# A change to a kernel

A Trainium2 kernel in Tile. Each change is traced through the code before it is run; then its result is given, and at the end why.

## The inputs

From the reference program:

~~~python
D_MODEL = 1024
BATCH = 1
SEQ = 1024
DEPTH = 1
A_HEADS = 4
A_HEAD_DIM = 64
A_WIDTH = A_HEADS * A_HEAD_DIM
IDX_HEADS = 4
IDX_DIM = 64
TOPK_MAX = 256
B_GROUPS = 4
B_WIDTH = 256
B_GROUP_DIM = B_WIDTH // B_GROUPS
CHUNK = 128
C_HEADS = 4
C_HEAD_DIM = 32
C_V_DIM = 2 * C_HEAD_DIM
C_WIDTH = C_HEADS * C_V_DIM
N_BRANCH = 3
D_FF = 4 * D_MODEL
Q_BLOCK = 128
EPS = 1e-6
NEG = -1e30
IN_SIZES = (
    A_WIDTH, A_WIDTH, A_WIDTH,
    IDX_HEADS * IDX_DIM, IDX_DIM, IDX_HEADS,
    2 * B_WIDTH,
    C_HEADS * 2 * C_HEAD_DIM,
    C_HEADS * 2 * C_HEAD_DIM,
    C_WIDTH,
    N_BRANCH * D_MODEL,
)
N_IN = sum(IN_SIZES)
kernel_name = "hybrid_dsa_gmlp_diffattn_gated"
_first_inputs = setup_inputs
_narrow_inputs = setup_inputs
~~~

The reference program's inputs, by name, type and shape:

~~~text
x: float32 [1, 1024, 1024]
attn_norm_g: float32 [1, 1024]
w_in: float32 [1, 1024, 5444]
idx_k_norm_g: float32 [1, 64]
idx_k_norm_b: float32 [1, 64]
sgu_norm_g: float32 [1, 256]
sgu_norm_b: float32 [1, 256]
sgu_w_s: float32 [1, 4, 128, 128]
sgu_b_s: float32 [1, 4, 128]
diff_lambda: float32 [1, 4, 32]
diff_subln_g: float32 [1, 64]
w_branch_a: float32 [1, 256, 1024]
w_branch_b: float32 [1, 256, 1024]
w_branch_c: float32 [1, 256, 1024]
w_out: float32 [1, 1024, 1024]
mlp_norm_g: float32 [1, 1024]
w_ff1: float32 [1, 1024, 4096]
w_ff2: float32 [1, 4096, 1024]
final_norm_g: float32 [1024]
~~~

## The kernel

This version passes the check below. Parts that the changes do not touch are left out, as marked.

~~~python
import math
from contextlib import ExitStack
import concourse.bass as bass
import concourse.tile as tile
from concourse import mybir
from concourse.masks import make_identity
# ... lines 7 to 12 stand in the diff
P = 128
S = 1024
D = 1024
NT = S // P
KC = D // P
# ... lines 18 to 25 left out
O_AQ, O_AK, O_AV, O_IQ, O_IK, O_B, O_CQ, O_CK, O_CV, O_G = (
    0, 256, 512, 768, 1024, 1092, 1604, 1860, 2116, 2372)
IKW = 68
def trunk_kernel(tc, x, attn_g, w_in, ikg, ikb, sgug, sgub, sguw, sgubs, dlam, dsub,
                 wba, wbb, wbc, w_out, mlp_g, w_ff1, w_ff2, fin_g, out):
    nc = tc.nc
    x, w_in, sguw, sgubs, dlam = x[0], w_in[0], sguw[0], sgubs[0], dlam[0]
    w_br = {"a": wba[0], "b": wbb[0], "c": wbc[0]}
    w_out, w_ff1, w_ff2, out = w_out[0], w_ff1[0], w_ff2[0], out[0]
    with ExitStack() as top:
        cst = top.enter_context(tc.tile_pool(name="cst", bufs=1, reuse_waits="tile"))
        bigctx = top.enter_context(ExitStack())
# ... lines 38 to 49 stand in the diff
            br, bh, bl = bufs
            shape = [P, kc, nb]
            sz = "%d" % (kc * nb)
            raw = pool.tile(shape, F32, name="wr", tag="wr" + sz, bufs=br)
            dma(raw, src[k0:k0 + kc * P, c0:c0 + nb].rearrange("(k p) n -> p k n", p=P))
            H = pool.tile(shape, F32R, name="wh", tag="wh" + sz, bufs=bh)
            L = pool.tile(shape, F32R, name="wl", tag="wl" + sz, bufs=bl)
            nc.scalar.copy(H, raw)
            nc.gpsimd.tensor_tensor(L, raw, hi(H), op=ALU.subtract)
            return H, L
        def mm(ps, pairs):
            n = len(pairs)
            for i, (st, mv) in enumerate(pairs):
                nc.tensor.matmul(ps, st, mv, start=(i == 0), stop=(i == n - 1))
        def split_pairs(chunks):
            pairs = []
# ... lines 66 to 72 stand in the diff
        nc.vector.memset(nhalf, -0.5)
        def rstd_of(ms, shape, name):
            r = small(shape, name)
            nc.gpsimd.tensor_tensor(r, ms, nhalf[:, 0:shape[1]], op=ALU.pow)
# ... lines 77 to 84 left out
        def to_T(hn, i, TH, TL, tpool):
            half, c = divmod(i, 4)
            for cg in range(2):
                tp = tpool.tile([P, 4, P], F32, name="tp", tag="tp")
                for k in range(4):
                    nc.tensor.transpose(tp[:, k, :], hn[:, (4 * cg + k) * P:(4 * cg + k + 1) * P], ident)
                dH = TH[half][:, 4 * cg:4 * cg + 4, c * P:(c + 1) * P]
                dL = TL[half][:, 4 * cg:4 * cg + 4, c * P:(c + 1) * P]
                nc.scalar.copy(dH, tp)
                nc.vector.tensor_tensor(dL, tp, hi(dH), op=ALU.subtract)
        def big_pair(name):
# ... lines 96 to 124 stand in the diff
                return load_slab(wp, w_in, 0, c0, 8, P, W1)
            xts = []
            g_bc = stk("g_bc", F32)
            for i in range(NT):
                xt = ebuf("xt") if i % 2 == 0 else ebuf("xt")
                dma(xt, x[i * P:(i + 1) * P, :])
# ... lines 131 to 177 stand in the diff
                nc.vector.bn_stats(st6, ikn[:, i, :])
                nc.vector.bn_aggr(mv[:, i, :], st6)
                store_v(ps, "c", i)
            cm = p1.tile([P, 2 * S], BF16, name="cm")
# ... lines 182 to 189 stand in the diff
            sb_bc = p1.tile([P, 256], F32, name="sb_bc")
            dma(sg_bc, sgug[0].partition_broadcast(P))
            dma(sb_bc, sgub[0].partition_broadcast(P))
            subg = p1.tile([P, 1], F32, name="subg")
# ... lines 194 to 202 stand in the diff
            for i in range(NT):
                nc.vector.tensor_scalar(ikn[:, i, :], ikn[:, i, :], mv[:, i, 0:1], ikrs[:, i:i + 1],
                                        op0=ALU.subtract, op1=ALU.mult)
            nc.vector.tensor_tensor(ikn, ikn, ikg_bc.unsqueeze(1).to_broadcast([P, NT, 64]), op=ALU.mult)
            nc.vector.tensor_tensor(ikn, ikn, ikb_bc.unsqueeze(1).to_broadcast([P, NT, 64]), op=ALU.add)
            KS1 = stk("iKH")
            KS2 = stk("iKL")
            for g in range(2):
                tp = pst.tile([P, 4, P], F32, name="tp", tag="tp")
# ... lines 212 to 218 left out
            def new_scr(name):
                return [[dram.tile([P, S], F32, name="%s%d%d" % (name, j, l)) for l in range(2)] for j in range(2)]
            def proj_T(c0, scr, lo0=0):
                for jt in range(2):
                    w_ = load_st(c0 + jt * P)
                    for half in range(2):
                        lo = lo0 if half == 0 else 0
# ... lines 226 to 233 stand in the diff
                        dma(scr[jt][0][:, cs], hi(H[:, 0:w]))
                        dma(scr[jt][1][:, cs], hi(L[:, 0:w]))
                        yield
# ... lines 237 to 247 left out
            def cmask(i, n):
                return cm[:, S - P * i:S - P * i + n]
            def index_head(h):
                j, r = divmod(h, 2)
                Q = stk("iQ")
                dma(hi(Q[0:64, 256:S]), iq_s[j][0][r * 64:(r + 1) * 64, 256:S])
# ... lines 254 to 267 stand in the diff
                index_head(h)
            pr = small([P, 2, 32], "lpr", 1)
            nc.vector.tensor_tensor(pr[:, 0, :], lq[:, 0, :], lq[:, 1, :], op=ALU.mult)
            nc.vector.tensor_tensor(pr[:, 1, :], lq[:, 2, :], lq[:, 3, :], op=ALU.mult)
# ... lines 272 to 277 left out
            M = {}
            NQ = len(QT)
            ON_ACT = (7, 4, 3)
            thr = p1.tile([P, NQ], F32, name="selthr")
            def to_float(K, tag):
                t = small([P, NQ], "selt", 2, I32)
                f = small([P, NQ], tag, 2, I32)
# ... lines 285 to 290 stand in the diff
                K = small([P, NQ], "selK", 1, I32)
                nc.vector.memset(K, INT_MIN)
                for b in range(31, -1, -1):
                    cand = small([P, NQ], "selc", 2, I32)
                    if b == 31:
                        nc.vector.memset(cand, 0)
                    else:
                        nc.vector.tensor_scalar(cand, K, 1 << b, None, op0=ALU.bitwise_or)
# ... lines 299 to 305 stand in the diff
                                                 accum_out=cnt[:, a:a + 1])
                        else:
                            nc.vector.tensor_scalar(junk[:, 0:P * (i + 1)], sc[i], th, None,
                                                    op0=ALU.is_lt, op1=ALU.add, accum_out=cnt[:, a:a + 1])
# ... lines 310 to 313 left out
                lo = small([P, NQ], "sello", 1, I32)
                hi_ = small([P, NQ], "selhi", 1, I32)
                K1 = small([P, NQ], "selK1", 1, I32)
# ... lines 317 to 323 left out
                nc.vector.tensor_scalar(hi_, hi_, 16, None, op0=ALU.logical_shift_left)
                nc.vector.tensor_tensor(K1, hi_, lo, op=ALU.bitwise_or)
                f1 = to_float(K1, "self")
                cnt = small([P, NQ], "selcnt", 2)
# ... lines 328 to 334 stand in the diff
                nc.vector.tensor_scalar(ge, cnt, float(TOPK), None, op0=ALU.is_ge)
# ... lines 336 to 356 stand in the diff
            def pv_pair(Pt, j, V, finish):
                O = pso.tile([P, 256], F32, name="O", tag="O")
                last = 2 * j + 1
                for m_ in range(j + 1):
                    blocks = [(kt, q) for kt in (2 * m_, 2 * m_ + 1) for q in range(2) if kt <= 2 * j + q]
                    w = len(blocks) * P
                    tp = pst.tile([P, 4, P], F32, name="tp", tag="tp")
                    order = sorted(range(len(blocks)), key=lambda b: -blocks[b][1])
                    def tr(b):
                        kt, q = blocks[b]
                        return nc.tensor.transpose(tp[:, b, :], Pt[q][:, kt * P:(kt + 1) * P], ident)
                    first = tr(order[0])
                    with tc.issue_after(first.ins):
# ... lines 370 to 377 stand in the diff
                        a = 0 if kt == 2 * m_ else 256
                        q0 = P if kt == last else 0
# ... lines 380 to 399 stand in the diff
                for h in range(4):
                    Qs, Ks = [], []
                    for sub in range(2):
                        hs = 2 * h + sub
                        j, r = divmod(hs, 4)
                        Q, Kk = stk("cQ"), stk("cK")
# ... lines 406 to 412 left out
                    for j in range(4):
                        Pt, r1s = [], []
                        for q in range(2):
                            i = 2 * j + q
# ... lines 417 to 428 stand in the diff
                            cc = small([P, 1], "ccc")
                            nc.vector.reciprocal(r1, s1)
                            nc.vector.reciprocal(r2, s2_)
                            nc.vector.scalar_tensor_tensor(cc, s1, neglam, r2, op0=ALU.mult, op1=ALU.mult)
                            nc.vector.scalar_tensor_tensor(E1[:, 0:n], E2[:, 0:n], cc, E1[:, 0:n],
                                                           op0=ALU.mult, op1=ALU.add)
                            Pt.append(E1)
                            r1s.append(r1)
# ... lines 437 to 461 stand in the diff
                                                axis=mybir.AxisListType.X, op=ALU.add)
                        ms = small([P, 4], "oms")
# ... lines 464 to 510 stand in the diff
                    ve = small([P, 1], "veb")
                    nc.vector.bn_stats(st6, gv)
# ... lines 513 to 515 left out
                    nc.vector.tensor_scalar(gv, gv, mv_[:, 0:1], r, op0=ALU.subtract, op1=ALU.mult)
                    nc.gpsimd.tensor_tensor(gv, gv, sg_bc, op=ALU.mult)
# ... lines 518 to 529 stand in the diff
                        ps = mmps()
# ... lines 531 to 585 stand in the diff
                    rs = slice(r * 64, r * 64 + 64)
                    Q, K1, K2 = stk("aQ"), stk("aK1"), stk("aK2")
                    dma(hi(Q[0:64, :]), aq_s[jq][0][rs, :])
# ... lines 589 to 593 left out
                    dma(hi(V), vscr["a"][h].rearrange("p k e -> p (k e)"))
                    for j in range(4):
                        Pt = []
# ... lines 597 to 626 stand in the diff
                        return False
                return True
            def run_all(g):
                while next(g, 0) is None:
                    pass
            sel = selection()
# ... lines 633 to 639 stand in the diff
                more = next(ca, 0) is None
                next(sel, 0)
                next(fill, 0)
                k += 1
# ... lines 644 to 679 stand in the diff
                return psm.tile([P, 512], F32, name="mm2", tag="mm2")
            x3 = [p2.tile([P, D], F32, name="x3_%d" % i) for i in range(NT)]
            h2 = [p2.tile([P, 8, 512], F32R, name="h2H%d" % i) for i in range(2)]
# ... lines 683 to 687 left out
            def wo_pairs(i, slab, k0):
                half, c = divmod(i, 4)
                cs = slice(c * P, (c + 1) * P)
# ... lines 691 to 717 left out
            fp = ph.enter_context(tc.tile_pool(name="fp", bufs=1, reuse_waits="tile", side="right"))
            FG = 4
            NG = D_FF // (FG * P)
            WF = (3, 5, 5)
# ... lines 722 to 760 left out
def kernel(**inputs):
# ... lines 762 to 768 left out
    for name in _INS:
        a = _np.ascontiguousarray(inputs[name])
        arrays[f"in_{name}_dram"] = a
        args.append(nc.dram_tensor(f"in_{name}_dram", a.shape, _mybir.dt.from_np(a.dtype), kind="ExternalInput").ap())
# ... lines 773 to 779 stand in the diff
~~~

## The check

Each version is built for the chip and then run in the instruction-level simulator with its race detector on. The run must end, and the outputs must be finite and agree with the reference within bounds. A version can fail by a data race, a semaphore race, a deadlock, NaN or inf, wrong values, a read of memory that it has not written, or a refusal by the build. The simulator fills memory that was never written with NaN and refuses most reads of bytes that still belong to an earlier tile. Tile gives a tile its slot at its first write; tiles of one tag take their slots in the order in which the code first writes them, while other ready work may be reordered; a deadlock over slots is found when the kernel is built.

## Change 1, to the kernel above

~~~diff
--- before.py
+++ after.py
@@ -7,6 +7,7 @@
 F32 = mybir.dt.float32
 F32R = mybir.dt.float32r
 BF16 = mybir.dt.bfloat16
+F16 = mybir.dt.float16
 I32 = mybir.dt.int32
 AF = mybir.ActivationFunctionType
 ALU = mybir.AluOpType
@@ -38,12 +39,12 @@
         big = bigctx.enter_context(tc.tile_pool(name="big", bufs=4, reuse_waits="tile", side="right"))
         wpctx = bigctx.enter_context(ExitStack())
         wp = wpctx.enter_context(tc.tile_pool(name="wp", bufs=1, reuse_waits="tile", side="right"))
-        sm = top.enter_context(tc.tile_pool(name="sm", bufs=1, reuse_waits="tile"))
         dram = top.enter_context(tc.tile_pool(name="dram", bufs=1, space=bass.MemoryType.DRAM))
         def dma(dst, src):
             nc.sync.dma_start(dst, src)
+        spool = [None]
         def small(shape, name, bufs=4, dtype=F32):
-            return sm.tile(shape, dtype, name=name, tag=name, bufs=bufs)
+            return spool[0].tile(shape, dtype, name=name, tag=name, bufs=bufs)
         def hi(t):
             return t.bitcast(F32)
         def load_slab(pool, src, k0, c0, kc, nb, bufs):
@@ -66,7 +67,7 @@
             for sh, sl, mh, ml in chunks:
                 pairs += [(sh, mh), (sh, ml), (sl, mh)]
             return pairs
-        W1 = (2, 2, 2)
+        W1 = (2, 3, 3)
         ident = cst.tile([P, P], F32, name="ident")
         make_identity(nc, ident)
         nhalf = cst.tile([P, 8], F32, name="nhalf")
@@ -96,29 +97,42 @@
             Hs = [big.tile([P, 8, 512], F32R, name=name + "H", tag="big") for _ in range(2)]
             Ls = [big.tile([P, 8, 512], F32R, name=name + "L", tag="big") for _ in range(2)]
             return Hs, Ls
-        m_b = [dram.tile([P, S], F32, name="m_b%d" % j) for j in range(8)]
-        t_g = {z: [dram.tile([P, S], F32, name="t_%s%d" % (z, j)) for j in range(8)] for z in "ac"}
+        t_g = {z: [dram.tile([P, S], F32, name="t_%s%d" % (z, j)) for j in range(8)] for z in "abc"}
+        y_s = {z: [[dram.tile([P, S], F32, name="y_%s%d%d" % (z, l, c)) for c in range(2)] for l in range(2)]
+               for z in "abc"}
         hH, hL = big_pair("h")
         with ExitStack() as ph:
             p1 = ph.enter_context(tc.tile_pool(name="p1", bufs=1, reuse_waits="tile"))
+            spool[0] = p1
             psm = ph.enter_context(tc.tile_pool(name="psm", bufs=3, space=bass.MemoryType.PSUM))
-            pss = ph.enter_context(tc.tile_pool(name="pss", bufs=1, space=bass.MemoryType.PSUM))
+            pss = ph.enter_context(tc.tile_pool(name="pss", bufs=2, space=bass.MemoryType.PSUM))
             pst = ph.enter_context(tc.tile_pool(name="pst", bufs=2, space=bass.MemoryType.PSUM))
             pso = ph.enter_context(tc.tile_pool(name="pso", bufs=1, space=bass.MemoryType.PSUM))
             def stk(name, dtype=F32R):
                 return p1.tile([P, S], dtype, name=name, tag="stk", bufs=6)
-            NE = 3
+            NE = 4
             def ebuf(name, dtype=F32):
                 return p1.tile([P, S], dtype, name=name, tag="E", bufs=NE)
-            def s2(name, shape=(P, 512), dtype=F32):
-                return p1.tile(list(shape), dtype, name=name, tag="s2", bufs=8)
+            def eu(name, dtype=F32):
+                return p1.tile([P, 1088], dtype, name=name, tag="Eu", bufs=2)
+            def ring(tag, bufs, n, dt=F32):
+                def f(name, shape=(P, n), dtype=dt):
+                    return p1.tile(list(shape), dtype, name=name, tag=tag, bufs=bufs)
+                return f
+            st2 = ring("st", 4, 512)
+            g1 = ring("g", 4, 256)
+            pt = ring("pt", 4, 512, F32R)
+            oa = ring("oa", 7, 256)
+            sja = ring("sja", 1, S, BF16)
+            sjd = ring("sjd", 1, S, BF16)
+            sjp = ring("sjp", 1, S, F16)
             YW = 2176
             def ybuf(name, dtype=F32R):
-                return p1.tile([P, YW], dtype, name=name, tag="y", bufs=4)
-            def yT_tiles(name):
-                return [ybuf(name + s)[:, 0:2 * S].rearrange("p (c n) -> p c n", c=2) for s in ("H", "L")]
+                return p1.tile([P, YW], dtype, name=name, tag="y", bufs=2)
             def mmps():
                 return psm.tile([P, 512], F32, name="mm", tag="mm")
+            def spsum():
+                return pss.tile([P, 512], F32, name="S", tag="S")
             def load_cols(c0):
                 return [load_slab(wp, w_in, 512 * i, c0, 4, 256, W1) for i in range(2)]
             def load_st(c0):
@@ -131,47 +145,54 @@
                 xts.append(xt)
                 if i == 0:
                     dma(g_bc, attn_g[0].partition_broadcast(P))
-                    cvk = []
+                    cv_parts = []
+                    for alloc, k0, kn in ((ybuf, 0, 6), (eu, 6, 2)):
+                        pair = [alloc(nm, F32R)[:, 0:kn * 324].rearrange("p (k n) -> p k n", k=kn)
+                                for nm in ("cvH", "cvL")]
+                        cv_parts.append((k0, kn, pair))
                     for s in range(2):
-                        raw = wp.tile([P, 4, 256], F32, name="wr", tag="wr1024", bufs=2)
+                        raw = wp.tile([P, 4, 256], F32, name="wr", tag="wr1024", bufs=W1[0])
                         dma(raw, w_in[512 * s:512 * s + 512, O_CV:O_CV + 256].rearrange("(k p) n -> p k n", p=P))
-                        raw2 = s2("rik", (P, 4, IKW))
+                        raw2 = st2("rik", (P, 4, IKW))
                         dma(raw2, w_in[512 * s:512 * s + 512, O_IK:O_IK + IKW].rearrange("(k p) n -> p k n", p=P))
-                        H = ybuf("cvH")[:, 0:1296].rearrange("p (k n) -> p k n", k=4)
-                        L = ybuf("cvL")[:, 0:1296].rearrange("p (k n) -> p k n", k=4)
-                        for src, lo, hi_ in ((raw, 0, 256), (raw2, 256, 324)):
-                            nc.scalar.copy(H[:, :, lo:hi_], src)
-                            nc.gpsimd.tensor_tensor(L[:, :, lo:hi_], src, hi(H[:, :, lo:hi_]), op=ALU.subtract)
-                        cvk.append((H, L))
+                        for k0, kn, (H, L) in cv_parts:
+                            a, b = max(k0, 4 * s), min(k0 + kn, 4 * s + 4)
+                            if a >= b:
+                                continue
+                            for src, lo, hi_ in ((raw, 0, 256), (raw2, 256, 324)):
+                                sv = src[:, a - 4 * s:b - 4 * s, :]
+                                dH, dL = H[:, a - k0:b - k0, lo:hi_], L[:, a - k0:b - k0, lo:hi_]
+                                nc.scalar.copy(dH, sv)
+                                nc.gpsimd.tensor_tensor(dL, sv, hi(dH), op=ALU.subtract)
+                    cvk = {k: (H[:, k - k0, :], L[:, k - k0, :]) for k0, kn, (H, L) in cv_parts
+                           for k in range(k0, k0 + kn)}
                 junk = stk("junk", F32)
                 rms_apply(xt, g_bc, xt, junk)
                 to_T(xt, i, hH, hL, pst)
-            def tok_chunks(i, slabs, n0=0, n1=256):
+            def cols(slabs):
+                return {k: (slabs[k // 4][0][:, k % 4, :], slabs[k // 4][1][:, k % 4, :]) for k in range(KC)}
+            def tok_chunks(i, ws):
                 half, c = divmod(i, 4)
-                ch = []
-                for k in range(KC):
-                    H, L = slabs[k // 4]
-                    ch.append((hH[half][:, k, c * P:(c + 1) * P], hL[half][:, k, c * P:(c + 1) * P],
-                               H[:, k % 4, n0:n1], L[:, k % 4, n0:n1]))
-                return ch
+                cs = slice(c * P, (c + 1) * P)
+                return [(hH[half][:, k, cs], hL[half][:, k, cs]) + ws[k] for k in range(KC)]
             def tr_chunks(half, w, lo=0):
                 H, L = w
                 return [(H[:, k, :], L[:, k, :], hH[half][:, k, lo:512], hL[half][:, k, lo:512])
                         for k in range(KC)]
             vscr = {"c": dram.tile([4, P, 8, P], F32, name="cvs"), "a": dram.tile([4, P, 8, P], F32, name="avs")}
             def store_v(ps, key, i):
-                vt = s2("vt", (P, 4, 2, 64), F32R)
+                vt = st2("vt", (P, 4, 2, 64), F32R)
                 pv = ps[:, 0:256].rearrange("p (h e) -> p h e", h=4)
                 nc.scalar.copy(vt[:, :, 0, :], pv)
                 nc.vector.tensor_tensor(vt[:, :, 1, :], pv, hi(vt[:, :, 0, :]), op=ALU.subtract)
                 dma(vscr[key].rearrange("h p k e -> p h k e")[:, :, i, :],
                     hi(vt).rearrange("p h l e -> p h (l e)"))
-            ikn = s2("ikn", (P, NT, 64))
+            ikn = sja("ikn", (P, NT, 64), F32)
             wh_sc = p1.tile([P, NT, 4], F32, name="wh_sc")
             mv = p1.tile([P, NT, 2], F32, name="ikmv")
             for i in range(NT):
                 ps = mmps()
-                mm(ps[:, 0:324], split_pairs(tok_chunks(i, cvk, 0, 324)))
+                mm(ps[:, 0:324], split_pairs(tok_chunks(i, cvk)))
                 nc.vector.tensor_copy(ikn[:, i, :], ps[:, 256:320])
                 nc.vector.tensor_copy(wh_sc[:, i, :], ps[:, 320:324])
                 st6 = small([P, 6], "st6")
@@ -182,8 +203,8 @@
             nc.gpsimd.memset(cm, 0.0)
             nc.gpsimd.affine_select(out=cm, in_=cm, compare_op=ALU.is_ge, fill=NEG, base=S,
                                     pattern=[[-1, 2 * S]], channel_multiplier=1)
-            ikg_bc = p1.tile([P, 64], F32, name="ikg_bc")
-            ikb_bc = p1.tile([P, 64], F32, name="ikb_bc")
+            early = sjd("early", (P, 512), F32)
+            ikg_bc, ikb_bc = early[:, 0:64], early[:, 64:128]
             dma(ikg_bc, ikg[0].partition_broadcast(P))
             dma(ikb_bc, ikb[0].partition_broadcast(P))
             sg_bc = p1.tile([P, 256], F32, name="sg_bc")
@@ -194,9 +215,24 @@
             dma(subg[0:64, :], dsub[0].unsqueeze(1))
             dma(subg[64:128, :], dsub[0].unsqueeze(1))
             nc.vector.tensor_scalar(subg, subg, 1.0 - LAM_INIT, None, op0=ALU.mult)
-            lq = p1.tile([P, 4, 32], F32, name="lq")
-            dma(lq.rearrange("p a b -> p (a b)"), dlam.rearrange("a b -> (a b)").partition_broadcast(P))
+            lq = early[:, 128:256].rearrange("p (a b) -> p a b", a=4)
+            dma(early[:, 128:256], dlam.rearrange("a b -> (a b)").partition_broadcast(P))
             neglam = p1.tile([P, 1], F32, name="neglam")
+            wl = st2("wsl", (P, 4, P))
+            dma(wl, sguw.rearrange("g t s -> t g s"))
+            nc.gpsimd.affine_select(out=wl, in_=wl, compare_op=ALU.is_ge, fill=0.0, base=0,
+                                    pattern=[[0, 4], [-1, P]], channel_multiplier=1)
+            wT = p1.tile([P, 4, P], F32, name="wsT")
+            tp = pst.tile([P, 4, P], F32, name="tp", tag="tp")
+            for g in range(4):
+                nc.tensor.transpose(tp[:, g, :], wl[:, g, :], ident)
+            nc.scalar.copy(wT, tp)
+            bsl = small([4, P], "bsl", 1)
+            dma(bsl, sgubs)
+            bsT = p1.tile([P, 4], F32, name="bsT")
+            tp = pst.tile([P, 4, P], F32, name="tp", tag="tp")
+            nc.tensor.transpose(tp[:, 0, 0:4], bsl, ident[0:4, 0:4])
+            nc.scalar.copy(bsT, tp[:, 0, 0:4])
             ikr = small([P, NT], "ikr", 1)
             nc.vector.tensor_scalar(ikr, mv[:, :, 1], EPS, None, op0=ALU.add)
             ikrs = rstd_of(ikr, [P, NT], "ikrs")
@@ -226,8 +262,8 @@
                         w = 512 - lo
                         ps = mmps()
                         mm(ps[:, 0:w], split_pairs(tr_chunks(half, w_, lo)))
-                        H = s2("stH", (P, 512), F32R)
-                        L = s2("stL", (P, 512), F32R)
+                        H = st2("stH", (P, 512), F32R)
+                        L = st2("stL", (P, 512), F32R)
                         nc.scalar.copy(H[:, 0:w], ps[:, 0:w])
                         nc.vector.tensor_tensor(L[:, 0:w], ps[:, 0:w], hi(H[:, 0:w]), op=ALU.subtract)
                         cs = slice(half * 512 + lo, half * 512 + 512)
@@ -254,14 +290,13 @@
                 dma(hi(Q[64:128, 256:S]), iq_s[j][1][r * 64:(r + 1) * 64, 256:S])
                 for i in QT:
                     n = P * (i + 1)
-                    ps = pss.tile([P, S], F32, name="S", tag="S")
+                    r_ = ebuf("ir")
                     for a in range(0, n, 512):
                         b = min(n, a + 512)
-                        nc.tensor.matmul(ps[:, a:b], Q[:, i * P:(i + 1) * P], KS1[:, a:b], start=True, stop=False)
-                        nc.tensor.matmul(ps[:, a:b], Q[0:64, i * P:(i + 1) * P], KS2[0:64, a:b],
-                                         start=False, stop=True)
-                    r_ = ebuf("ir")
-                    nc.scalar.activation(r_[:, 0:n], ps[:, 0:n], AF.Relu, scale=0.0625)
+                        ps = spsum()[:, 0:b - a]
+                        nc.tensor.matmul(ps, Q[:, i * P:(i + 1) * P], KS1[:, a:b], start=True, stop=False)
+                        nc.tensor.matmul(ps, Q[0:64, i * P:(i + 1) * P], KS2[0:64, a:b], start=False, stop=True)
+                        nc.scalar.activation(r_[:, a:b], ps, AF.Relu, scale=0.0625)
                     nc.vector.scalar_tensor_tensor(sc[i], r_[:, 0:n], wh_sc[:, i, h:h + 1],
                                                    cmask(i, n) if h == 0 else sc[i], op0=ALU.mult, op1=ALU.add)
             for h in range(4):
@@ -285,6 +320,8 @@
                 nc.vector.tensor_scalar(t, K, 31, INT_MAX, op0=ALU.arith_shift_right, op1=ALU.bitwise_and)
                 nc.vector.tensor_tensor(f, K, t, op=ALU.bitwise_xor)
                 return f
+            def sjunk(i):
+                return (sja if i in ON_ACT else sjd)("junk")
             def selection():
                 for a, i in enumerate(QT):
                     nc.vector.memset(thr[:, a:a + 1], float(P * (i + 1) - TOPK * (2 if i in ON_ACT else 1)))
@@ -299,7 +336,7 @@
                     f = to_float(cand, "self")
                     cnt = small([P, NQ], "selcnt", 2)
                     for a, i in enumerate(QT):
-                        junk = s2("selj", (P, S), BF16)
+                        junk = sjunk(i)
                         th = f[:, a:a + 1].bitcast(F32)
                         if i in ON_ACT:
                             nc.scalar.activation(junk[:, 0:P * (i + 1)], sc[i], AF.Sign, bias=th, scale=-1.0,
@@ -328,7 +365,7 @@
                 nc.vector.memset(cnt, 0.0)
                 for a, i in enumerate(QT):
                     if i in ON_ACT:
-                        junk = s2("selj", (P, S), BF16)
+                        junk = sjunk(None)
                         nc.vector.tensor_scalar(junk[:, 0:P * (i + 1)], sc[i], f1[:, a:a + 1].bitcast(F32), None,
                                                 op0=ALU.is_ge, op1=ALU.add, accum_out=cnt[:, a:a + 1])
                 ge = small([P, NQ], "selge", 2, I32)
@@ -336,21 +373,25 @@
                 nc.vector.copy_predicated(K, ge, K1)
                 yield
                 tau = to_float(K, "tau")
+                ms_ = [eu("M%d" % k) for k in range(2)]
+                mplace = {6: (ms_[0], 0), 5: (ms_[0], 896), 3: (ms_[0], 1664),
+                          7: (ms_[1], 0), 4: (ms_[1], 1024), 2: (ms_[1], 1664)}
                 for a, i in enumerate(QT):
                     n = P * (i + 1)
                     th = tau[:, a:a + 1].bitcast(F32)
-                    gt = s2("selj", (P, S), BF16)[:, 0:n]
-                    eq = s2("seleq", (P, S), BF16)[:, 0:n]
+                    gt = sja("selgt")[:, 0:n]
+                    eq = sjd("seleq")[:, 0:n]
                     cg = small([P, 1], "selcg", 2)
                     need = small([P, 1], "selneed", 2)
                     nc.vector.tensor_scalar(gt, sc[i], th, None, op0=ALU.is_gt, op1=ALU.add, accum_out=cg)
                     nc.vector.tensor_scalar(eq, sc[i], th, None, op0=ALU.is_equal)
                     nc.vector.tensor_scalar(need, cg, -1.0, float(TOPK), op0=ALU.mult, op1=ALU.add)
-                    pf = ebuf("pf")[:, 0:n]
+                    pf = sjp("pf")[:, 0:n]
                     nc.vector.tensor_tensor_scan(pf, eq, cm[:, 0:n], 0.0, op0=ALU.add, op1=ALU.add)
                     nc.vector.scalar_tensor_tensor(eq, pf, need, eq, op0=ALU.is_le, op1=ALU.mult)
                     nc.vector.tensor_tensor(gt, gt, eq, op=ALU.add)
-                    m = p1.tile([P, n], BF16, name="M%d" % i)
+                    t_, o_ = mplace[i]
+                    m = t_.bitcast(BF16)[:, o_:o_ + n]
                     nc.vector.tensor_scalar(m, gt, -1.0, -NEG, op0=ALU.add, op1=ALU.mult)
                     M[i] = m
                     yield
@@ -370,8 +411,8 @@
                         for b in order[1:]:
                             tr(b)
                     tpf = tp.rearrange("p k n -> p (k n)")
-                    H = s2("ptH", (P, 512), F32R)
-                    L = s2("ptL", (P, 512), F32R)
+                    H = pt("ptH")
+                    L = pt("ptL")
                     nc.scalar.copy(H[:, 0:w], tpf[:, 0:w])
                     nc.vector.tensor_tensor(L[:, 0:w], tpf[:, 0:w], hi(H[:, 0:w]), op=ALU.subtract)
                     for kt in (2 * m_, 2 * m_ + 1):
@@ -380,20 +421,25 @@
                         for part, T in enumerate((H, L)):
                             nc.tensor.matmul(O[:, q0:256], V[:, kt * P:(kt + 1) * P], T[:, a:a + 256 - q0],
                                              start=(kt == 0 and part == 0), stop=(kt == last and part == 1))
-                lo = s2("olo", (64, 256))
+                lo = oa("olo", (64, 256))
                 nc.scalar.copy(lo, O[64:128, :])
                 finish(O, lo)
-            def softmax_tile(ps, n, mask, scale, name):
+            def softmax_tile(logits, n, mask, scale, name):
                 E = ebuf(name)
-                m = small([P, 1], name + "m", 6)
-                nc.vector.tensor_tensor_reduce(out=E[:, 0:n], in0=ps[:, 0:n], in1=mask, op0=ALU.add, op1=ALU.min,
-                                               scale=-scale, scalar=3e38, accum_out=m)
+                m = None
+                for a in range(0, n, 512):
+                    b = min(n, a + 512)
+                    mp = small([P, 1], name + "m", 6)
+                    nc.vector.tensor_tensor_reduce(out=E[:, a:b], in0=logits(a, b), in1=mask[:, a:b], op0=ALU.add,
+                                                   op1=ALU.min, scale=-scale, scalar=3e38, accum_out=mp)
+                    if m is not None:
+                        nc.vector.tensor_tensor(mp, mp, m, op=ALU.min)
+                    m = mp
                 s_ = small([P, 1], name + "s", 6)
                 nc.scalar.activation(E[:, 0:n], E[:, 0:n], AF.Exp, bias=m, scale=-1.0, accum_out=s_)
                 return E, s_
             cq_s, ck_s = new_scr("cq"), new_scr("ck")
             aq_s, ak_s = new_scr("aq"), new_scr("ak")
-            state = {}
             def c_attention():
                 o_s = [dram.tile([P, 4, 256], F32, name="o_s%d" % g) for g in range(2)]
                 scale = 32.0 ** -0.5
@@ -417,12 +463,12 @@
                             n = P * (i + 1)
                             es = []
                             for sub in range(2):
-                                ps = pss.tile([P, S], F32, name="S", tag="S")
-                                for a in range(0, n, 512):
-                                    b = min(n, a + 512)
-                                    nc.tensor.matmul(ps[:, a:b], Qs[sub][:, i * P:(i + 1) * P], Ks[sub][:, a:b],
+                                def logits(a, b, sub=sub, i=i):
+                                    ps = spsum()[:, 0:b - a]
+                                    nc.tensor.matmul(ps, Qs[sub][:, i * P:(i + 1) * P], Ks[sub][:, a:b],
                                                      start=True, stop=True)
-                                es.append(softmax_tile(ps, n, cmask(i, n), scale, "cE"))
+                                    return ps
+                                es.append(softmax_tile(logits, n, cmask(i, n), scale, "cE"))
                             (E1, s1), (E2, s2_) = es
                             r1 = small([P, 1], "cr1", 6)
                             r2 = small([P, 1], "cr2")
@@ -437,25 +483,23 @@
                             if q == 0:
                                 yield
                         def finish(O, lo, j=j, h=h, r1s=r1s):
-                            oT = s2("oT", (64, 256))
+                            oT = oa("oT", (64, 256))
                             nc.vector.tensor_tensor(oT, O[0:64, :], lo, op=ALU.add)
                             tp = pst.tile([P, 4, P], F32, name="tp", tag="tp")
                             for q in range(2):
                                 nc.tensor.transpose(tp[:, q, 0:64], oT[:, q * P:(q + 1) * P], ident[0:64, 0:64])
-                            ot = s2("ot", (P, 2, 64))
+                            ot = oa("ot", (P, 2, 64))
                             for q in range(2):
                                 nc.scalar.activation(ot[:, q, :], tp[:, q, 0:64], AF.Copy, scale=r1s[q])
                             dma(o_s[j // 2][:, 2 * (j % 2):2 * (j % 2) + 2, h * 64:(h + 1) * 64], ot)
                         pv_pair(Pt, j, V, finish)
                         yield
-                yc = yT_tiles("yc")
-                state["c"] = yc
                 for g in range(2):
                     tps = [pst.tile([P, 4, P], F32, name="tp", tag="tp") for _ in range(2)]
                     og = ebuf("og").rearrange("p (i c) -> p i c", i=4)
                     dma(og, o_s[g])
                     for k in range(4):
-                        sq = s2("osq", (P, 256))
+                        sq = oa("osq")
                         ss = small([P, 4], "oss")
                         nc.vector.tensor_tensor(sq, og[:, k, :], og[:, k, :], op=ALU.mult)
                         nc.vector.tensor_reduce(ss, sq.rearrange("p (h e) -> p h e", h=4),
@@ -464,47 +508,33 @@
                         nc.vector.tensor_scalar(ms, ss, 1.0 / 64, EPS, op0=ALU.mult, op1=ALU.add)
                         r = rstd_of(ms, [P, 4], "orstd")
                         ov = og[:, k, :].rearrange("p (h e) -> p h e", h=4)
-                        on = s2("on", (P, 4, 64))
+                        on = oa("on", (P, 4, 64))
                         nc.vector.tensor_tensor(on, ov, r.unsqueeze(2).to_broadcast([P, 4, 64]), op=ALU.mult)
                         onf = on.rearrange("p h e -> p (h e)")
                         for c in range(2):
                             nc.tensor.transpose(tps[c][:, k, :], onf[:, c * P:(c + 1) * P], ident)
                     for c in range(2):
                         tpf = tps[c].rearrange("p k n -> p (k n)")
-                        dH = yc[0][:, c, g * 512:(g + 1) * 512]
-                        dL = yc[1][:, c, g * 512:(g + 1) * 512]
+                        dH, dL = pt("ycH"), pt("ycL")
                         nc.scalar.activation(dH, tpf, AF.Copy, scale=subg)
                         nc.vector.scalar_tensor_tensor(dL, tpf, subg, hi(dH), op0=ALU.mult, op1=ALU.subtract)
+                        for l, d_ in enumerate((dH, dL)):
+                            dma(y_s["c"][l][c][:, g * 512:(g + 1) * 512], hi(d_))
                     yield
             def sgu():
-                wl = s2("wsl", (P, 4, P))
-                dma(wl, sguw.rearrange("g t s -> t g s"))
-                nc.gpsimd.affine_select(out=wl, in_=wl, compare_op=ALU.is_ge, fill=0.0, base=0,
-                                        pattern=[[0, 4], [-1, P]], channel_multiplier=1)
-                wT = s2("wsT", (P, 4, P))
-                tp = pst.tile([P, 4, P], F32, name="tp", tag="tp")
-                for g in range(4):
-                    nc.tensor.transpose(tp[:, g, :], wl[:, g, :], ident)
-                nc.scalar.copy(wT, tp)
-                bsl = small([4, P], "bsl", 1)
-                dma(bsl, sgubs)
-                bsT = p1.tile([P, 4], F32, name="bsT")
-                tp = pst.tile([P, 4, P], F32, name="tp", tag="tp")
-                nc.tensor.transpose(tp[:, 0, 0:4], bsl, ident[0:4, 0:4])
-                nc.scalar.copy(bsT, tp[:, 0, 0:4])
                 def gelu2(ps, dst):
-                    sq = s2("gsq", (P, 256))
+                    sq = g1("gsq")
                     nc.scalar.activation(sq, ps, AF.Square)
                     nc.vector.tensor_scalar(sq, sq, 0.044715, 1.0, op0=ALU.mult, op1=ALU.add)
                     nc.vector.tensor_tensor(sq, sq, ps, op=ALU.mult)
                     nc.scalar.activation(sq, sq, AF.Tanh, scale=GELU_C)
                     nc.vector.scalar_tensor_tensor(dst, sq, 1.0, ps, op0=ALU.add, op1=ALU.mult)
-                vs = load_cols(O_B + 256)
+                vs = cols(load_cols(O_B + 256))
                 vn_s = [dram.tile([P, 4, 256], F32, name="vn_s%d" % g) for g in range(2)]
                 for i in range(NT):
                     ps = mmps()
                     mm(ps[:, 0:256], split_pairs(tok_chunks(i, vs)))
-                    gv = s2("gv", (P, 256))
+                    gv = g1("gv")
                     gelu2(ps[:, 0:256], gv)
                     st6 = small([P, 6], "st6")
                     mv_ = small([P, 2], "mvb")
@@ -518,12 +548,10 @@
                     nc.gpsimd.tensor_tensor(gv, gv, sb_bc, op=ALU.add)
                     dma(vn_s[i // 4][:, i % 4, :], gv)
                     yield
-                us = load_cols(O_B)
-                yb = yT_tiles("yb")
-                state["b"] = yb
+                us = cols(load_cols(O_B))
                 for g2 in range(2):
-                    u = p1.tile([P, S], F32, name="u", tag="Eu", bufs=2).rearrange("p (i c) -> p i c", i=4)
-                    vn = p1.tile([P, S], F32, name="vn", tag="Eu", bufs=2).rearrange("p (i c) -> p i c", i=4)
+                    u = eu("u")[:, 0:S].rearrange("p (i c) -> p i c", i=4)
+                    vn = eu("vn")[:, 0:S].rearrange("p (i c) -> p i c", i=4)
                     dma(vn, vn_s[g2])
                     for k in range(4):
                         i = 4 * g2 + k
@@ -531,55 +559,41 @@
                         mm(ps[:, 0:256], split_pairs(tok_chunks(i, us)))
                         gelu2(ps[:, 0:256], u[:, k, :])
                         yield
+                    yield
                     for g in range(4):
-                        pv = pso.tile([P, 256], F32, name="O", tag="O").rearrange("p (i e) -> p i e", i=4)
-                        nc.tensor.matmul(pv, wT[:, g, :], vn[:, :, g * 64:(g + 1) * 64],
-                                         start=True, stop=True)
+                        pv = mmps()[:, 0:256].rearrange("p (i e) -> p i e", i=4)
+                        nc.tensor.matmul(pv, wT[:, g, :], vn[:, :, g * 64:(g + 1) * 64], start=True, stop=True)
                         uv = u[:, :, g * 64:(g + 1) * 64]
                         nc.vector.scalar_tensor_tensor(uv, pv, bsT[:, g:g + 1], uv, op0=ALU.add, op1=ALU.mult)
+                    yield
                     for c in range(2):
-                        for k2 in range(2):
-                            tp = pso.tile([P, 256], F32, name="O", tag="O")
-                            for k in range(2):
-                                nc.tensor.transpose(tp[:, k * P:(k + 1) * P],
-                                                    u[:, 2 * k2 + k, c * P:(c + 1) * P], ident)
-                            t0 = g2 * 512 + k2 * 256
-                            dH = yb[0][:, c, t0:t0 + 256]
-                            dL = yb[1][:, c, t0:t0 + 256]
-                            nc.scalar.activation(dH, tp, AF.Copy, scale=0.5)
-                            nc.vector.scalar_tensor_tensor(dL, tp, 0.5, hi(dH), op0=ALU.mult, op1=ALU.subtract)
+                        tp = mmps()
+                        for k in range(4):
+                            nc.tensor.transpose(tp[:, k * P:(k + 1) * P], u[:, k, c * P:(c + 1) * P], ident)
+                        yt = [st2("yt", (P, 512), F32R) for _ in range(2)]
+                        nc.scalar.activation(yt[0], tp, AF.Copy, scale=0.5)
+                        nc.vector.scalar_tensor_tensor(yt[1], tp, 0.5, hi(yt[0]), op0=ALU.mult, op1=ALU.subtract)
+                        for l in range(2):
+                            dma(y_s["b"][l][c][:, g2 * 512:(g2 + 1) * 512], hi(yt[l]))
                     yield
             def proj_v(c0, key):
-                slabs = load_cols(c0)
+                slabs = cols(load_cols(c0))
                 for i in range(NT):
                     ps = mmps()
                     mm(ps[:, 0:256], split_pairs(tok_chunks(i, slabs)))
                     store_v(ps, key, i)
                     yield
-            def br_pairs(w, z, half):
-                hs = slice(half * 512, half * 512 + 512)
-                (bH, bL), (yH, yL) = w, state[z]
-                return split_pairs([(bH[:, k, :], bL[:, k, :], yH[:, k, hs], yL[:, k, hs]) for k in range(2)])
-            def load_br(z, j):
-                return load_slab(wp, w_br[z], 0, j * P, 2, P, (1, 2, 2))
             def gates(z, zi):
                 for j in range(8):
                     w_ = load_st(O_G + zi * D + j * P)
-                    bw = load_br(z, j) if z == "b" else None
                     for half in range(2):
                         ps = mmps()
                         mm(ps, split_pairs(tr_chunks(half, w_)))
-                        t = s2("gt")
+                        t = st2("gt")
                         nc.scalar.activation(t, ps, AF.Tanh, scale=0.5)
-                        if z == "b":
-                            pb = mmps()
-                            mm(pb, br_pairs(bw, z, half))
-                            nc.vector.scalar_tensor_tensor(t, t, 1.0, pb, op0=ALU.add, op1=ALU.mult)
-                        dma((m_b if z == "b" else t_g[z])[j][:, half * 512:half * 512 + 512], t)
+                        dma(t_g[z][j][:, half * 512:half * 512 + 512], t)
                         yield
             def a_attention():
-                ya = yT_tiles("ya")
-                state["a"] = ya
                 scale = 64.0 ** -0.5
                 for h in range(4):
                     jq, r = divmod(h, 2)
@@ -597,30 +611,38 @@
                         for q in range(2):
                             i = 2 * j + q
                             n = P * (i + 1)
-                            ps = pss.tile([P, S], F32, name="S", tag="S")
-                            for a in range(0, n, 512):
-                                b = min(n, a + 512)
-                                nc.tensor.matmul(ps[:, a:b], Q[:, i * P:(i + 1) * P], K1[:, a:b],
-                                                 start=True, stop=False)
-                                nc.tensor.matmul(ps[:, a:b], Q[0:64, i * P:(i + 1) * P], K2[0:64, a:b],
+                            def logits(a, b, i=i):
+                                ps = spsum()[:, 0:b - a]
+                                nc.tensor.matmul(ps, Q[:, i * P:(i + 1) * P], K1[:, a:b], start=True, stop=False)
+                                nc.tensor.matmul(ps, Q[0:64, i * P:(i + 1) * P], K2[0:64, a:b],
                                                  start=False, stop=True)
-                            E, s_ = softmax_tile(ps, n, M[i] if i in M else cmask(i, n), scale, "aE")
+                                return ps
+                            E, s_ = softmax_tile(logits, n, M[i] if i in M else cmask(i, n), scale, "aE")
                             rr = small([P, 1], "arr")
                             nc.vector.reciprocal(rr, s_)
                             nc.gpsimd.tensor_scalar(E[:, 0:n], E[:, 0:n], rr, 1.0, op0=ALU.mult, op1=ALU.mult)
                             Pt.append(E)
                         def finish(O, lo, j=j, rs=rs, jq=jq):
-                            yf = s2("yf", (P, 256))
-                            nc.vector.tensor_tensor(yf[rs, :], O[0:64, :], lo, op=ALU.add)
-                            dH = ya[0][rs, jq, j * 256:(j + 1) * 256]
-                            dL = ya[1][rs, jq, j * 256:(j + 1) * 256]
-                            nc.scalar.copy(dH, yf[rs, :])
-                            nc.vector.tensor_tensor(dL, yf[rs, :], hi(dH), op=ALU.subtract)
+                            yf = oa("yf", (64, 256))
+                            yt = [oa("yt", (64, 256), F32R) for _ in range(2)]
+                            nc.vector.tensor_tensor(yf, O[0:64, :], lo, op=ALU.add)
+                            nc.scalar.copy(yt[0], yf)
+                            nc.vector.tensor_tensor(yt[1], yf, hi(yt[0]), op=ALU.subtract)
+                            for l in range(2):
+                                dma(y_s["a"][l][jq][rs, j * 256:(j + 1) * 256], hi(yt[l]))
                         pv_pair(Pt, j, V, finish)
                         yield
             def chain(*gens):
                 for g in gens:
                     yield from g
+            def zipped(*gens):
+                gens = list(gens)
+                while gens:
+                    for g in list(gens):
+                        if next(g, 0) == 0:
+                            gens.remove(g)
+                        else:
+                            yield
             def step(g, n=1):
                 for _ in range(n):
                     if next(g, 0) == 0:
@@ -633,7 +655,8 @@
             for g in (proj_T(O_CQ, cq_s), proj_T(O_CK, ck_s)):
                 for _ in g:
                     step(sel)
-            fill = chain(proj_T(O_AQ, aq_s), proj_T(O_AK, ak_s), proj_v(O_AV, "a"), sgu(), gates("b", 1))
+            fill = chain(zipped(sgu(), chain(proj_T(O_AQ, aq_s), proj_T(O_AK, ak_s), gates("c", 2))),
+                         proj_v(O_AV, "a"), gates("b", 1), gates("a", 0))
             ca = c_attention()
             more, k = True, 0
             while more:
@@ -644,36 +667,54 @@
                 if k % 2:
                     next(fill, 0)
             run_all(sel)
-            run_all(fill)
-            fill = chain(gates("c", 2), gates("a", 0))
             aa = a_attention()
             while next(aa, 0) is None:
                 next(fill, 0)
                 next(fill, 0)
             run_all(fill)
+            yT = {}
+            for z in "bca":
+                if z == "b":
+                    b2 = [ybuf("ybH"), ybuf("ybL")]
+                    tiles = [[t[:, c * S:(c + 1) * S] for c in range(2)] for t in b2]
+                elif z == "c":
+                    tiles = [[stk("ycT") for c in range(2)] for l in range(2)]
+                else:
+                    tiles = [[stk("yaT") for c in range(2)], [ebuf("yaT", F32R) for c in range(2)]]
+                for l in range(2):
+                    for c in range(2):
+                        dma(hi(tiles[l][c]), y_s[z][l][c])
+                yT[z] = tiles
             mH, mL = big_pair("m")
             for j in range(8):
-                wa, wc = load_br("a", j), load_br("c", j)
-                ta, t_c, mb = stk("ta", F32), stk("tc", F32), stk("mb", F32)
-                dma(ta, t_g["a"][j])
-                dma(t_c, t_g["c"][j])
-                dma(mb, m_b[j])
+                bw = {}
+                for z in "bca":
+                    raw, bH, bL = g1("wr", (P, 2, P)), oa("wh", (P, 2, P), F32R), oa("wl", (P, 2, P), F32R)
+                    dma(raw, w_br[z][:, j * P:(j + 1) * P].rearrange("(k p) n -> p k n", p=P))
+                    nc.scalar.copy(bH, raw)
+                    nc.gpsimd.tensor_tensor(bL, raw, hi(bH), op=ALU.subtract)
+                    bw[z] = bH, bL
                 for half in range(2):
                     hs = slice(half * 512, half * 512 + 512)
-                    pc, pa = mmps(), mmps()
-                    mm(pc, br_pairs(wc, "c", half))
-                    mm(pa, br_pairs(wa, "a", half))
-                    c_, a_ = t_c[:, hs], ta[:, hs]
-                    nc.vector.scalar_tensor_tensor(c_, c_, 1.0, pc, op0=ALU.add, op1=ALU.mult)
-                    nc.gpsimd.tensor_tensor(c_, c_, mb[:, hs], op=ALU.add)
-                    nc.vector.scalar_tensor_tensor(a_, a_, 1.0, pa, op0=ALU.add, op1=ALU.mult)
-                    nc.gpsimd.tensor_tensor(a_, a_, c_, op=ALU.add)
+                    acc = None
+                    for z in "bca":
+                        (bH, bL), (yH, yL) = bw[z], yT[z]
+                        t = (st2("tg") if z != "c" else pt("tg", dtype=F32))
+                        dma(t, t_g[z][j][:, hs])
+                        ps = mmps()
+                        mm(ps, split_pairs([(bH[:, k, :], bL[:, k, :], yH[k][:, hs], yL[k][:, hs])
+                                            for k in range(2)]))
+                        nc.vector.scalar_tensor_tensor(t, t, 1.0, ps, op0=ALU.add, op1=ALU.mult)
+                        if acc is not None:
+                            nc.gpsimd.tensor_tensor(t, t, acc, op=ALU.add)
+                        acc = t
                     dH = mH[half][:, j, :]
-                    nc.scalar.activation(dH, a_, AF.Copy, scale=0.5)
-                    nc.vector.scalar_tensor_tensor(mL[half][:, j, :], a_, 0.5, hi(dH),
+                    nc.scalar.activation(dH, acc, AF.Copy, scale=0.5)
+                    nc.vector.scalar_tensor_tensor(mL[half][:, j, :], acc, 0.5, hi(dH),
                                                    op0=ALU.mult, op1=ALU.subtract)
         with ExitStack() as ph:
             p2 = ph.enter_context(tc.tile_pool(name="p2", bufs=1, reuse_waits="tile"))
+            spool[0] = p2
             psm = ph.enter_context(tc.tile_pool(name="psm2", bufs=6, space=bass.MemoryType.PSUM))
             pst = ph.enter_context(tc.tile_pool(name="pst2", bufs=2, space=bass.MemoryType.PSUM))
             def mmps():
@@ -773,7 +814,7 @@
     for i, (shape, dtype) in enumerate(_OUTS):
         dt = _mybir.dt.from_np(_np.dtype(dtype))
         args.append(nc.dram_tensor(f"out_{i}_dram", shape, dt, kind="ExternalOutput").ap())
-    with _tile.TileContext(nc) as tc:
+    with _tile.TileContext(nc, schedule_with_timeline_sim=True) as tc:
         trunk_kernel(tc, *args)
     r = _run(nc, [arrays], core_ids=[0])
     return r.results[0]["out_0_dram"]
~~~

### Trace

1. Hunks in order.
- Imports: `F16`.
- Pools: `sm` goes; `small` allocates from `spool[0]`. `W1` becomes (2,3,3).
- DRAM: `m_b` goes, `t_g` gains "b", `y_s` is added.
- PSUM: `pss` becomes two one-bank tiles.
- SBUF rings: `NE`=4; `s2` splits into st, g, pt, oa, sja and sjd, and sjp is added; `y` has 2 slots; `eu` has width 1088.
- The cv weights are spread over `ybuf` and `eu`; `ikn`, `ikg_bc`, `ikb_bc` and `lq` move into sja/sjd.
- SGU weights are prepared early.
- `index_head` and `softmax_tile` work per 512 chunk.
- Masks are packed in two `eu` tiles; `pf` becomes F16.
- y parts go through DRAM.
- `zipped` is added; the fill order changes and `run_all(fill)` before `a_attention` is removed.
- The tail merges three branches; the build uses `schedule_with_timeline_sim=True`.

2. PSUM. psm 3 + pss 2 + pst 2 + pso 1 = 8 banks. Each chunk `spsum()[:, 0:b - a]` has at most 512 fp32, which is one bank; the Trainium skill's PSUM page gives exactly 8 banks of 2 KiB. The count closes.

3. SBUF growth in bytes.
- wp: +8192 for two more slabs, −5120 for the removed branch slabs.
- E +4096, Eu +512.
- Rings: 8192+4096+8192+7168+6144 = 33792 against 16384, so +17408.
- y −17408, masks −8448, wsT +2048, small constants −1024.
- Net +256. The total needs `small` tags in left-out lines, so it cannot be formed.

4. Packed shapes. `eu` is 1088 fp32 = 2176 bf16. M6 0–896, M5 896–1664, M3 1664–2176; M7 0–1024, M4 1024–1664, M2 1664–2048. Nothing overlaps. For cv, 6·324 = 1944 ≤ 2176 and 2·324 = 648 ≤ 1088. All eight k are written: s=0 gives k 0–3; s=1 gives 4–5 to `ybuf` and 6–7 to `eu`.

5. Is F16 enough for `pf`? It holds counts up to 1024, and fp16 represents integers exactly to 2048. `cm[:, 0:n]` is 0 there, since n ≤ S. Values close; whether the builder accepts an F16 scan output is not shown.

6. Softmax by chunk. Each chunk writes `E[:, a:b]` and its minimum; `tensor_tensor(mp, mp, m, op=ALU.min)` joins them before `Exp` with `bias=m`. For n=1024 there are two chunks and two `mp` of 6 slots. Correct.

7. Slabs under `zipped`. `vs` holds two of three H slots while `load_st` uses the third; `us` replaces `vs` after its eighth step. No cycle shows. In the tail, six weight tiles of oa's seven are live per j, and the next j follows their release.

8. Could `eu` deadlock between u/vn and the masks? `sgu` is every second fill step at first, so its sixteenth step (u, vn of g2=1) is fill step 31. After t loop trips fill has advanced t + ceil(t/2), so this is trip 21. Selection has 8 steps before the loop and, if each bit yields (that line is left out), writes masks near trip 26. So u and vn come first, and their remaining work needs no mask. The slots free.

9. The removed `run_all(fill)`. Who writes `aq_s`, `ak_s` and `vscr["a"]` before `a_attention` is traced? Previously the drain closed this. Now only the loop's steps count:
```
next(fill, 0)
k += 1
if k % 2: next(fill, 0)
```
Trip 1 takes 2 steps, trip 2 takes 1, trip 3 takes 2.

10. Trips of the loop. `c_attention` yields at `if q == 0: yield` and after `pv_pair`: 2·4·4 = 32, plus 2 in the g loop, giving 34. Trip 35 sees `next(ca, 0)` return 0, finishes its body, and ends. Fill steps are 35 + 18 odd trips = 53. Lines 406 to 412 are left out; they sit among the Q, K and V loads, and no printed line shows a yield there.

11. Steps needed. `sgu` yields 8 for vn, then per g2 4 + 1 + 1 + 1 = 7, so 22. The other chain yields 4 + 4 for the two `proj_T` and 16 for `gates("c", 2)`, so 24. `zipped` gives 46; an exhausted generator is removed without yielding. `proj_v(O_AV, "a")` then runs i=0 on step 47, i=1 on 48, i=6 on 53, i=7 on 54. So `aq_s` and `ak_s` are complete, but step 53 leaves i=7 unstored.

12. Does anything else advance fill first? After the loop comes `run_all(sel)`, which moves only `sel`. Then `while next(aa, 0) is None:` calls `aa` before its two `next(fill, 0)`. The first call runs h=0 up to the yield after `pv_pair`, and contains
```
dma(hi(V), vscr["a"][h].rearrange("p k e -> p (k e)"))
```
This reads all eight k blocks. Block k=7 is stored only by the next fill step, in `dma(vscr[key]...[:, :, i, :], ...)`. Tile derives dependencies from the traced order, so the later store waits for this read, not the reverse.

13. Consequence. `V[:, 896:1024]` of head 0 takes DRAM bytes never written. For j=3 the loop reaches kt=7 and multiplies by them, so rows 768 to 1023 would get NaN if the run went on. Heads 1 to 3 load later, after i=7 is stored, and are whole. The schedule cannot repair this, because the order is fixed at tracing.

14. Remaining places. `y_s["a"]` is covered by four j of 256 columns and both `rs` halves; "c" and "b" by two g of 512 columns. The tail adds b, c, a and scales by 0.5 as before. These close.

15. Weighing. The V load ahead of its last block follows from the printed counts, 53 against 54, on every schedule. Space and the F16 scan are only possible faults. An unseen yield in lines 406 to 412 would shift the count and save the kernel. The forecast is a read of never-written memory, with NaN behind it.

Verdict before the run: it reads memory that it has not written, or goes out of bounds (chance of passing: 27 in 100).

### Result

The version produced NaN or inf.

~~~text
NonfiniteError: avs_347 has 16384 nan elements, 12.5%
~~~

## Trying a fix

Steps 11 to 13 found this fault: `avs` is `vscr["a"]`, and 16384 is 128·128, the unstored k=7 block; 12.5% is one eighth of head 0's 131072 elements. The repair must finish `proj_v` before `a_attention`, whatever the loop's step count, while leaving the gates as filler.

~~~diff
--- before.py
+++ after.py
@@ -656,6 +656,7 @@
                 for _ in g:
                     step(sel)
-            fill = chain(zipped(sgu(), chain(proj_T(O_AQ, aq_s), proj_T(O_AK, ak_s), gates("c", 2))),
-                         proj_v(O_AV, "a"), gates("b", 1), gates("a", 0))
+            need_a = chain(zipped(sgu(), chain(proj_T(O_AQ, aq_s), proj_T(O_AK, ak_s), gates("c", 2))),
+                           proj_v(O_AV, "a"))
+            fill = chain(need_a, gates("b", 1), gates("a", 0))
             ca = c_attention()
             more, k = True, 0
@@ -668,4 +669,5 @@
                     next(fill, 0)
             run_all(sel)
+            run_all(need_a)
             aa = a_attention()
             while next(aa, 0) is None:
~~~

`run_all(need_a)` traces the i=7 store before head 0's V load, so that load waits for it. `fill` then finds `need_a` exhausted and goes on to `gates("b", 1)`. No tile, slot count or order inside the filler changes, so the space that already built should still fit. The remaining risk is a wrong value in the attention's y parts or the tail's merge, which the NaN could have hidden; the printed lines there agree. Chance of passing: 86 in 100.

The patched version passed the check.

The run confirms that finishing `need_a` before `a_attention` is traced cures the fault, under the simulator; the patched version was not run on a chip. By the printed counts it traces early only the last step of `proj_v`, giving up just that step as filler inside `a_attention`; the gates still interleave. The merged tail and the masks were checked only together with the rest.

## Why change 1 failed

The deciding rule is Tile's: it takes dependencies from the traced order, so a load traced before a store does not wait for it, and each filler store must be traced before the first load that needs it. Before the change this load had two guards: `proj_v` came third in `fill` and ended at step 16 of the loop's 53, and `run_all(fill)` drained whatever was left. The change moved `proj_v` behind `zipped` and dropped the drain. A chip would be harmed: V would take whatever bytes the DRAM held.

The trace in hindsight. Steps 10 to 12 decided it, and they hold. Step 9 is false in "Previously the drain closed this": in the old order the loop's own steps had already stored all three before the drain.

Step 13 is false in "rows 768 to 1023 would get NaN". With j=3 and kt=7, `q0 = P if kt == last else 0` gives `O[:, 128:256]`, so only rows 896 to 1023 take that block.

Step 8 rested on a left-out line about the bit yields, step 10 on lines 406 to 412, and step 11 on lines 513 to 515 in the first loop of `sgu`. The first result agrees with the count of 53 steps. The patched version keeps the space layout and the F16 scan of step 15, so the build and the check accept both; neither was a fault.

To carry over. When a change reorders a filler generator or drops its full drain, count the consumer's yields against the producer's and check that every block is stored, in traced order, before the first load that reads it.
